# A change to a kernel

A Trainium2 kernel in Tile. Each change is traced through the code before it is run; then its result is given, and at the end why.

## The inputs

From the reference program:

~~~python
D_MODEL = 1024
BATCH = 1
SEQ = 512
DEPTH = 2
GRID_W = 64
CTX_LEN = 256
HEAD_DIM = 64
BRANCH_W = 256
N_BRANCH = 4
A_Q_HEADS = 4
A_KV_HEADS = 2
D_Q_HEADS = 4
D_KV_HEADS = 2
FNET_GROUPS = 4
SGU_GROUPS = 4
GROUP_W = 64
CHUNK = 128
Q_BLOCK = 128
WINDOW = 128
ROPE_BASE = 10000.0
EPS = 1e-6
KV_W = 128
IN_SIZES = (BRANCH_W, KV_W, KV_W, BRANCH_W,
            BRANCH_W, KV_W, KV_W, BRANCH_W,
            BRANCH_W, BRANCH_W,
            BRANCH_W, BRANCH_W, BRANCH_W)
IN_W = 9 * BRANCH_W + 4 * KV_W
kernel_name = "hybrid_prefix_dit_block"
_drawn_inputs = setup_inputs
def setup_inputs(seed: int = 0) -> dict:
    key = jax.random.key(seed)
    ks = jax.random.split(key, 24)
    f32 = jnp.float32
    nrm = lambda k, shape, s: jax.random.normal(k, shape, f32) * s
    return {
        'x': nrm(ks[0], (BATCH, SEQ, D_MODEL), 1.0),
        'c': nrm(ks[1], (BATCH, D_MODEL), 1.0),
        'ctx': nrm(ks[2], (BATCH, CTX_LEN, D_MODEL), 1.0),
        'c_ctx': nrm(ks[3], (D_MODEL,), 1.0),
        'norm_w': 1.0 + nrm(ks[4], (DEPTH, D_MODEL), 0.02),
        'w_ada': nrm(ks[5], (DEPTH, D_MODEL, 3 * D_MODEL), 0.5 * D_MODEL ** -0.5),
        'b_ada': nrm(ks[6], (DEPTH, 3 * D_MODEL), 0.02),
        'w_in': nrm(ks[7], (DEPTH, D_MODEL, IN_W), D_MODEL ** -0.5),
        'qn_a': 1.0 + nrm(ks[8], (DEPTH, HEAD_DIM), 0.02),
        'kn_a': 1.0 + nrm(ks[9], (DEPTH, HEAD_DIM), 0.02),
        'qn_d': 1.0 + nrm(ks[10], (DEPTH, HEAD_DIM), 0.02),
        'kn_d': 1.0 + nrm(ks[11], (DEPTH, HEAD_DIM), 0.02),
        'sink_d': nrm(ks[12], (DEPTH, D_Q_HEADS), 0.5),
        'w_fnet': nrm(ks[13], (DEPTH, FNET_GROUPS, GROUP_W, GROUP_W), GROUP_W ** -0.5),
        'w_sp': nrm(ks[14], (DEPTH, SGU_GROUPS, CHUNK, CHUNK), CHUNK ** -0.5),
        'b_sp': 1.0 + nrm(ks[15], (DEPTH, SGU_GROUPS, CHUNK), 0.02),
        'w_br': nrm(ks[16], (DEPTH, N_BRANCH, BRANCH_W, D_MODEL), BRANCH_W ** -0.5),
        'w_merge': nrm(ks[17], (DEPTH, D_MODEL, N_BRANCH * D_MODEL), D_MODEL ** -0.5),
        'b_merge': nrm(ks[18], (DEPTH, N_BRANCH * D_MODEL), 0.02),
        'w_out': nrm(ks[19], (DEPTH, D_MODEL, D_MODEL), D_MODEL ** -0.5),
    }
def setup_inputs(seed=0):
    import zlib
    import numpy as np
    out = dict(_drawn_inputs(seed))
    spreads = {}
    factors = {'ctx': 5.779,
     'norm_w': 8.0,
     'b_ada': 3.632,
     'qn_a': 8.0,
     'kn_a': 8.0,
     'qn_d': 8.0,
     'kn_d': 8.0,
     'sink_d': 8.0,
     'b_sp': 8.0,
     'b_merge': 8.0}
    for name, (base, spread) in spreads.items():
        noise = np.random.default_rng([zlib.crc32(name.encode()), seed]).standard_normal(out[name].shape)
        drawn = base * np.exp(spread * noise) if base else spread * noise
        out[name] = jnp.asarray(drawn.astype(out[name].dtype))
    for name, factor in factors.items():
        out[name] = (out[name] * factor).astype(out[name].dtype)
    return out
~~~

## The kernel

This version passes the check below. Parts that the changes do not touch are left out, as marked.

~~~python
import numpy as np
import concourse.bass as bass
from concourse import mybir
dt = mybir.dt
F32 = dt.float32
F32R = dt.float32r
BF16 = dt.bfloat16
AF = mybir.ActivationFunctionType
ALU = mybir.AluOpType
AX = mybir.AxisListType
P = 128
D = 1024
KT = 8
NL = 512
NC = 256
NT = NL + NC
DEPTH = 2
EPS = 1e-6
NEG = -1.0e30
(B_K1, B_K2, B_QA1, B_QA2, B_V0, B_V1, B_QD1, B_QD2, B_AZ, B_DZ, B_CV0, B_CV1,
 B_CU, B_CZ, B_BF, B_BZ) = (0, 1, 2, 3, 4, 5, 6, 7, 8, 10, 12, 13, 14, 16, 18, 20)
NBLK = 22
R_A, R_D, R_B, R_C = 0, 1, 2, 3
S_BADA, S_NORM, S_BM, S_QK, S_SINK, S_N = 0, 24, 32, 64, 70, 74
C_COS, C_SIN, C_ID, C_BONE, C_CC, C_SC, C_N = (0, 512, 1024, 1152, 1280, 1408, 1536)
def hybrid_trunk(tc, xt, cv, win, wm, wo, wada, sm, bsp, wsp, wfn, kc, kmask, dfl, dfc, out):
    nc = tc.nc
    V = nc.vector
    A = nc.scalar
    G = nc.gpsimd
    T = nc.tensor
    from contextlib import ExitStack
    with ExitStack() as es:
        def pool(name, bufs, space=bass.MemoryType.SB):
            return es.enter_context(tc.tile_pool(name=name, bufs=bufs, space=space))
        pc = pool("const", 1)
        ph = pool("h", 16)
        pk = pool("k", 10)
        pq = pool("q", 4)
        pm = pool("m", 8)
        pz = pool("z", 4)
        py = pool("yb", 8)
        ps = pool("sc", 5)
        pw = pool("w", 3)
        pg = pool("small", 8)
        pp = pool("psum", 4, bass.MemoryType.PSUM)
        pps = pool("psum_s", 1, bass.MemoryType.PSUM)
        ppt = pool("psum_t", 2, bass.MemoryType.PSUM)
        pd = pool("dram", 1, bass.MemoryType.DRAM)
        def mm_tile(n, name):
            t = pp.tile([P, 512], F32, name=name, tag="mm")
            return t[:, :n]
        def sc(name, n=NT, dtype=F32):
            t = ps.tile([P, NT], dtype, name=name, tag="sc")
            return t[:, :n] if n != NT else t
        def mt(name, dtype=F32):
            return pm.tile([P, NT], dtype, name=name, tag="m")
        def small(name, n=1):
            t = pg.tile([P, 8], F32, name=name, tag="small")
            return t[:, :n]
        k = pc.tile([P, C_N], F32, name="kconst")
        nc.scalar.dma_start(k, kc)
        cos, sin = k[:, C_COS:C_COS + NL], k[:, C_SIN:C_SIN + NL]
        ident = k[:, C_ID:C_ID + P]
        bone = k[:, C_BONE:C_BONE + P]
        kb = pc.tile([P, 3 * P], BF16, name="kbf")
# ... lines 67 to 71 left out
        ones = pc.tile([P, P], F32, name="ones")
# ... lines 73 to 75 left out
        craw = pc.tile([P, KT, 2], F32, name="craw")
        nc.scalar.dma_start(craw, cv)
        cth = pc.tile([P, KT, 2], F32, name="cth")
        A.activation(cth, craw, AF.Tanh, scale=0.5)
        V.tensor_scalar(cth, cth, 0.5, 0.5, op0=ALU.mult, op1=ALU.add)
        cpad = pc.tile([P, KT, 32], F32, name="cpad")
        V.memset(cpad, 0.0)
        V.tensor_mul(cpad[:, :, 0:2], cth, craw)
        x2d = pd.tile([P, KT, NT], F32, name="x2d")
        cnt = [0]
        def wsplit(src, n, name):
            raw = pw.tile([P, 640], F32, name=f"wr_{name}", tag="wraw", bufs=2)
            nc.sync.dma_start(raw[:, :n], src)
            hi = pw.tile([P, 640], F32R, name=f"wh_{name}", tag="whi")
            lo = pw.tile([P, 640], F32R, name=f"wl_{name}", tag="wlo", bufs=2)
            A.copy(hi[:, :n], raw[:, :n])
            cnt[0] += 1
            eng = V if cnt[0] % 2 else G
            eng.tensor_sub(lo[:, :n], raw[:, :n], hi[:, :n].bitcast(F32))
            return hi, lo
        def mm3(ps_l, ps_c, wh, wl, xh, xl, first, last):
            for dst, c0, c1 in ((ps_l, 0, NL), (ps_c, NL, NT)):
                if dst is None:
                    continue
                T.matmul(dst, wh, xh[:, c0:c1], start=first, stop=False)
                T.matmul(dst, wh, xl[:, c0:c1], start=False, stop=False)
            for dst, c0, c1 in ((ps_l, 0, NL), (ps_c, NL, NT)):
                if dst is None:
                    continue
                T.matmul(dst, wl, xh[:, c0:c1], start=False, stop=last)
        def split(full, w, n0=0, hname="", pl=None, eng=None):
            hi, lo = pl(hname + "h"), pl(hname + "l")
            A.copy(hi[:, n0:w], full[:, n0:w])
            (eng or G).tensor_sub(lo[:, n0:w], full[:, n0:w], hi[:, n0:w].bitcast(F32))
            return hi, lo
        def rsqrt(dst, src_ps, n, scale, tmp):
            for pst, c0, c1 in src_ps:
                V.tensor_scalar(tmp[:, c0:c1], pst, scale, EPS, op0=ALU.mult, op1=ALU.add)
            c0, c1 = src_ps[0][1], src_ps[-1][2]
            A.activation(dst[:, c0:c1], tmp[:, c0:c1], AF.Abs_reciprocal_sqrt)
            return c0, c1
        def newton(y, v, t, c0, c1):
            A.activation(t[:, c0:c1], y[:, c0:c1], AF.Square)
            V.scalar_tensor_tensor(out=t[:, c0:c1], in0=t[:, c0:c1], scalar=-0.5,
                                   in1=v[:, c0:c1], op0=ALU.mult, op1=ALU.mult)
            V.scalar_tensor_tensor(out=y[:, c0:c1], in0=t[:, c0:c1], scalar=1.5,
                                   in1=y[:, c0:c1], op0=ALU.add, op1=ALU.mult)
        xin = None
        for l in range(DEPTH):
            last = l == DEPTH - 1
            W = NT if not last else NL
            smt = pc.tile([P, S_N], F32, name=f"sm{l}")
            nc.scalar.dma_start(smt, sm[l])
            bmh = pc.tile([P, 32], F32, name=f"bmh{l}")
            V.tensor_scalar(bmh, smt[:, S_BM:S_BM + 32], 0.5, None, op0=ALU.mult)
            nsink = pc.tile([P, 4], F32, name=f"ns{l}")
            V.tensor_scalar(nsink, smt[:, S_SINK:S_SINK + 4], -1.0, None, op0=ALU.mult)
            mod = pc.tile([P, 24, 2], F32, name=f"mod{l}")
            def ada(jb):
                acc = mm_tile(512, f"ada{l}_{jb}")
                for kk in range(KT):
                    w = pw.tile([P, 640], F32, name=f"aw{l}_{jb}_{kk}", tag="wraw", bufs=2)
                    nc.sync.dma_start(w[:, :512], wada[l, jb, kk])
                    g = 32 * (kk % 4)
                    T.matmul(acc[g:g + 32, :], cpad[:, kk, :], w[:, :512],
                             start=(kk < 4), stop=(kk >= 4), tile_position=(0, g))
                asb = sc(f"asb{l}_{jb}", 512)
                V.tensor_copy(asb, acc)
                tp = ppt.tile([P, 512], F32, name=f"atp{l}_{jb}", tag="t")
                for i in range(4):
                    T.transpose(tp[:, i * P:(i + 1) * P], asb[:, i * P:(i + 1) * P], ident)
                red = small(f"ared{l}_{jb}", 8)
                V.tensor_reduce(out=red.rearrange("p (i v) -> p i v", v=2),
                                in_=tp.rearrange("p (i g c) -> p i c g", g=4, c=32)[:, :, 0:2, :],
                                op=ALU.add, axis=AX.X)
                V.tensor_tensor(out=mod[:, 4 * jb:4 * jb + 4, :],
                                in0=red.rearrange("p (i v) -> p i v", v=2),
                                in1=smt[:, S_BADA + 4 * jb:S_BADA + 4 * jb + 4].unsqueeze(2).to_broadcast([P, 4, 2]),
                                op=ALU.add)
            amul = pc.tile([P, KT, 2], F32, name=f"amul{l}")
            def mk_a(h):
                s = slice(4 * h, 4 * h + 4)
                V.scalar_tensor_tensor(
                    out=amul[:, s, :], in0=mod[:, 8 + 4 * h:12 + 4 * h, :], scalar=1.0,
                    in1=smt[:, S_NORM + 4 * h:S_NORM + 4 * h + 4].unsqueeze(2).to_broadcast([P, 4, 2]),
                    op0=ALU.add, op1=ALU.mult)
            if l == 0:
# ... lines 163 to 168 left out
            for kk in range(KT):
                if kk == 0:
                    acc = pk.tile([P, NT], F32, name=f"sq{l}_{kk}", tag="k")
# ... lines 172 to 179 left out
            rv = pk.tile([P, NT], F32, name=f"rv{l}", tag="k")
            rr = pk.tile([P, NT], F32, name=f"rr{l}", tag="k")
            rt = pk.tile([P, NT], F32, name=f"rt{l}", tag="k")
            c0, c1 = rsqrt(rr, [(nl_ps, 0, NL), (nc_ps, NL, NT)], NT, 1.0 / D, rv)
            newton(rr, rv, rt, c0, c1)
            hh, hl = [], []
            for half in range(2):
                if l == 0:
                    ada(half)
                    ada(2 + half)
                else:
                    ada(half)
                    ada(2 + half)
                mk_a(half)
                for kk in range(4 * half, 4 * half + 4):
                    t = sc(f"hx{l}_{kk}")
                    V.tensor_mul(t, xin[kk], rr)
                    hi = ph.tile([P, NT], F32R, name=f"hh{l}_{kk}", tag="h")
                    lo = ph.tile([P, NT], F32R, name=f"hl{l}_{kk}", tag="h")
# ... lines 199 to 204 left out
                    hl.append(lo)
            def proj(b, name, ctx=True, lat=True):
                pl_ = mm_tile(NL, f"pl_{name}{l}") if lat else None
                pcx = mm_tile(NC, f"pc_{name}{l}") if ctx else None
                for half in range(2):
                    wh, wl = wsplit(win[l, b, :, half * 512:half * 512 + 512], 512, f"{name}{l}_{half}")
                    for i in range(4):
                        kk = half * 4 + i
                        mm3(pl_, pcx, wh[:, i * P:(i + 1) * P], wl[:, i * P:(i + 1) * P],
                            hh[kk], hl[kk], kk == 0, kk == KT - 1)
                r = []
                if lat:
                    r.append((pl_, 0, NL))
                if ctx:
                    r.append((pcx, NL, NT))
                return r
            def vproj(b0, name, ntok):
                accs = [pp.tile([P, 2, 256], F32, name=f"v_{name}{l}_{i}", tag="mm")
# ... lines 223 to 239 left out
            def rope(p1, p2, col, name, rope_lat=True):
                c0, c1 = p1[0][1], p1[-1][2]
                cs = slice(c0, c1)
                s1, s2 = mt(f"s1{name}"), mt(f"s2{name}")
                t1, t2 = mt(f"t1{name}"), mt(f"t2{name}")
                for (pa, q0, q1), (pb, _, _) in zip(p1, p2):
                    A.activation(t1[:, q0:q1], pa, AF.Copy, scale=smt[:, col:col + 1])
                    A.activation(s1[:, q0:q1], pa, AF.Square)
                    A.activation(t2[:, q0:q1], pb, AF.Copy, scale=smt[:, col + 1:col + 2])
                    A.activation(s2[:, q0:q1], pb, AF.Square)
                G.tensor_add(s1[:, cs], s1[:, cs], s2[:, cs])
                ss = []
                for (_, q0, q1) in p1:
                    st = mm_tile(q1 - q0, f"ss{name}{q0}")
                    T.matmul(st, bone, s1[:, q0:q1], start=True, stop=True)
                    ss.append((st, q0, q1))
                r = mt(f"r{name}")
                rsqrt(r, ss, None, 1.0 / 64, s2)
                newton(r, s2, s1, c0, c1)
                V.tensor_mul(t1[:, cs], t1[:, cs], r[:, cs])
                G.tensor_mul(t2[:, cs], t2[:, cs], r[:, cs])
                L = slice(0, NL)
                V.tensor_mul(s1[:, L], t1[:, L], sin)
                G.tensor_mul(s2[:, L], t2[:, L], sin)
                V.tensor_mul(t1[:, L], t1[:, L], cos)
                V.tensor_mul(r[:, L], t2[:, L], cos)
                V.tensor_sub(t1[:, L], t1[:, L], s2[:, L])
                V.tensor_add(t2[:, L], s1[:, L], r[:, L])
                o = []
                for i, t in enumerate((t1, t2)):
                    hi, lo = mt(f"yh{i}{name}", F32R), sc(f"yl{i}{name}", dtype=F32R)
                    A.copy(hi[:, cs], t[:, cs])
                    V.tensor_sub(lo[:, cs], t[:, cs], hi[:, cs].bitcast(F32))
                    o.append((hi, lo))
                return o, cs
            def stack_q(yy, cs, name):
                tiles = []
                for kv in range(2):
                    qt_ = pq.tile([P, 2, NT], F32R, name=f"qs{name}{kv}", tag="q")
                    for hh_ in range(2):
                        h = 2 * kv + hh_
                        for half in range(2):
                            for part in range(2):
                                nc.sync.dma_start(
                                    qt_[64 * part + 32 * half:64 * part + 32 * half + 32, hh_, cs].bitcast(F32),
                                    yy[half][part][32 * h:32 * h + 32, cs].bitcast(F32))
                    tiles.append(qt_)
                return tiles
            def stack_k(yy, cs, br, name):
                res = []
                for kv in range(2):
                    pair = []
                    for part in range(2):
                        kt_ = pk.tile([P, NT], F32R, name=f"ks{name}{kv}{part}", tag="k")
# ... lines 294 to 306 left out
            KS = [stack_k(yk, csk, 0, "a" + nm), stack_k(yk, csk, 1, "d" + nm)]
# ... lines 308 to 310 left out
            QA = stack_q(yq, csq, "a" + nm)
            va = vproj(B_V0, "v", 6)
            vt = []
            for i in range(2):
                vt.append(pk.tile([P, 3, 256], F32, name=f"vt{l}_{i}", tag="k"))
            for t in range(6):
                A.copy(vt[t // 3][:, t % 3, :], va[t // 2][:, t % 2, :])
            def vtile(t, br, kv):
                return vt[t // 3][:, t % 3, br * P + kv * 64: br * P + kv * 64 + 64]
            def zproj(b, name):
                res = []
                for kk in range(2):
                    z = proj(b + kk, f"{name}{kk}", ctx=not last)
                    th = sc(f"th{name}{kk}{l}")
                    zt = pz.tile([P, NT], F32, name=f"z{name}{kk}{l}", tag="z")
                    for pst, q0, q1 in z:
                        A.activation(th[:, q0:q1], pst, AF.Tanh, scale=0.5)
                        V.scalar_tensor_tensor(out=zt[:, q0:q1], in0=th[:, q0:q1], scalar=1.0,
                                               in1=pst, op0=ALU.add, op1=ALU.mult)
                    res.append(zt)
                return res
            def ytile(nm_):
                return py.tile([P, NT], F32R, name=nm_, tag="yb")
            def finish(o_parts, zt, name):
                f = sc(f"yf{name}")
                for ap, q0, q1 in o_parts:
                    V.scalar_tensor_tensor(out=f[:, q0:q1], in0=ap, scalar=0.5, in1=zt[:, q0:q1],
                                           op0=ALU.mult, op1=ALU.mult)
                return split(f, W, 0, f"yb{name}", ytile)
            def attend(br, kv, QS, zt):
                kp = KS[br][kv]
                o_l = mm_tile(NL, f"ol{br}{kv}{l}")
                o_c = mm_tile(NC, f"oc{br}{kv}{l}") if not last else None
                for qt_ in range(W // P):
                    lat = qt_ < 4
                    pts = []
                    for hh_ in range(2):
                        h = 2 * kv + hh_
                        tagn = f"{br}{h}{qt_}{l}"
                        s = pps.tile([P, 1024], F32, name=f"s{tagn}", tag="s")
                        qap = QS[kv][:, hh_, qt_ * P:(qt_ + 1) * P]
                        if not lat:
                            k0, kts = 512, [4, 5]
                            T.matmul(s[:, 512:768], qap, kp[0][:, NL:NT], start=True, stop=False)
# ... lines 355 to 379 left out
                        mx = small(f"mx{tagn}")
                        V.reduce_max(out=mx, in_=sv, axis=AX.X)
                        ng = small(f"ng{tagn}")
                        if br == 0:
                            V.tensor_scalar(ng, mx, -0.125, None, op0=ALU.mult)
                        else:
                            V.tensor_scalar(ng, mx, -0.125, nsink[:, h:h + 1], op0=ALU.mult, op1=ALU.min)
                        p = sc(f"p{tagn}")
                        sm_ = small(f"su{tagn}")
                        A.activation(p[:, :nk], sv, AF.Exp, bias=ng, scale=0.125, accum_out=sm_)
                        if br == 1:
                            e = small(f"es{tagn}")
                            A.activation(e, smt[:, S_SINK + h:S_SINK + h + 1], AF.Exp, bias=ng)
                            V.tensor_add(sm_, sm_, e)
                        rs = small(f"rs{tagn}")
                        V.reciprocal(rs, sm_)
                        V.tensor_scalar(p[:, :nk], p[:, :nk], rs, None, op0=ALU.mult)
                        pt = sc(f"pt{tagn}")
                        for g0 in range(0, len(kts), 3):
                            g1 = min(len(kts), g0 + 3)
                            tp = ppt.tile([P, 512], F32, name=f"tp{tagn}{g0}", tag="t")
                            for i in range(g0, g1):
                                T.transpose(tp[:, (i - g0) * P:(i - g0 + 1) * P],
                                            p[:, i * P:(i + 1) * P], ident)
                            if g0 == 0:
                                V.tensor_copy(pt[:, g0 * P:g1 * P], tp[:, :(g1 - g0) * P])
                            else:
                                A.copy(pt[:, g0 * P:g1 * P], tp[:, :(g1 - g0) * P])
                        pts.append(pt)
                    dst = o_l[:, qt_ * P:(qt_ + 1) * P] if lat else o_c[:, (qt_ - 4) * P:(qt_ - 3) * P]
                    for i, kt_ in enumerate(kts):
                        for hh_ in range(2):
                            T.matmul(dst[64 * hh_:64 * hh_ + 64, :], vtile(kt_, br, kv),
                                     pts[hh_][:, i * P:(i + 1) * P], start=(i == 0),
                                     stop=(i == len(kts) - 1), tile_position=(0, 64 * hh_))
                parts = [(o_l, 0, NL)]
                if not last:
                    parts.append((o_c, NL, NT))
                return finish(parts, zt, f"{br}{kv}{l}")
            def run_attn(br, QS, z):
                return [attend(br, kv, QS, z[kv]) for kv in range(2)]
            M = [None] * KT
            MH, ML = [None] * KT, [None] * KT
            def merge(r, yb, first, final):
                for j in range(KT):
                    g_l = mm_tile(NL, f"gl{l}{r}{j}")
                    g_c = mm_tile(NC, f"gc{l}{r}{j}") if not last else None
                    y_l = mm_tile(NL, f"yl{l}{r}{j}")
                    y_c = mm_tile(NC, f"yc{l}{r}{j}") if not last else None
                    for half in range(2):
                        wh, wl = wsplit(wm[l, r, j, :, half * 640:half * 640 + 640], 640,
                                        f"m{l}{r}{j}{half}")
                        for i in range(5):
                            kk = half * 5 + i
                            a, b = wh[:, i * P:(i + 1) * P], wl[:, i * P:(i + 1) * P]
                            if kk < KT:
                                mm3(g_l, g_c, a, b, hh[kk], hl[kk], kk == 0, kk == KT - 1)
                            else:
                                mm3(y_l, y_c, a, b, yb[kk - KT][0], yb[kk - KT][1], kk == KT, kk == KT + 1)
                    g = sc(f"g{l}{r}{j}")
                    if first:
                        M[j] = mt(f"M{l}{j}")
                        dst = M[j]
                    else:
                        dst = g
                    segs = [(g_l, y_l, 0, NL)] + ([(g_c, y_c, NL, NT)] if not last else [])
                    for gp, yp, q0, q1 in segs:
                        A.activation(g[:, q0:q1], gp, AF.Tanh, scale=0.5,
                                     bias=bmh[:, r * 8 + j:r * 8 + j + 1])
                        V.scalar_tensor_tensor(out=dst[:, q0:q1], in0=g[:, q0:q1], scalar=1.0, in1=yp,
                                               op0=ALU.add, op1=ALU.mult)
                    if not first:
                        (V if final else G).tensor_add(M[j][:, :W], M[j][:, :W], g[:, :W])
                    if final:
                        hi = pk.tile([P, NT], F32R, name=f"MH{l}{j}", tag="k")
                        if j % 2 == 0:
                            mlp = pq.tile([P, 2, NT], F32R, name=f"ML{l}{j}", tag="q")
                        lo = mlp[:, j % 2, :]
                        A.activation(hi[:, :W], M[j][:, :W], AF.Copy, scale=0.5)
                        V.scalar_tensor_tensor(out=lo[:, :W], in0=M[j][:, :W], scalar=0.5,
                                               in1=hi[:, :W].bitcast(F32), op0=ALU.mult, op1=ALU.subtract)
                        MH[j], ML[j] = hi, lo
            az = zproj(B_AZ, "a")
            pq1 = proj(B_QD1, "qd1", ctx=not last)
            pq2 = proj(B_QD2, "qd2", ctx=not last)
            yq, csq = rope(pq1, pq2, S_QK + 2, "qd" + nm)
            QD = stack_q(yq, csq, "d" + nm)
            yb_a = run_attn(0, QA, az)
            dz = zproj(B_DZ, "d")
            yb_d = run_attn(1, QD, dz)
            merge(R_A, yb_a, True, False)
            merge(R_D, yb_d, False, False)
            wspt = sc(f"wsp{l}", 512)
            nc.scalar.dma_start(wspt, wsp[l])
            bspt = sc(f"bsp{l}", 256)
            nc.scalar.dma_start(bspt, bsp[l])
            u = pq.tile([P, 2, NT], F32, name=f"u{l}", tag="q")
            for kk in range(2):
                for pst, q0, q1 in proj(B_CU + kk, f"cu{kk}", ctx=not last):
                    A.activation(u[:, kk, q0:q1], pst, AF.Gelu)
            ntok = W // P
            vps = vproj(B_CV0, "cv", ntok)
            vg = pq.tile([P, 6, 256], F32, name=f"vg{l}", tag="q")
            for t in range(ntok):
                A.activation(vg[:, t, :], vps[t // 2][:, t % 2, :], AF.Gelu)
            cz = zproj(B_CZ, "c")
            yb_c = []
            for kk in range(2):
                sp_l = mm_tile(NL, f"spl{l}{kk}")
                sp_c = mm_tile(NC, f"spc{l}{kk}") if not last else None
                for t in range(ntok):
                    dst = sp_l[:, t * P:(t + 1) * P] if t < 4 else sp_c[:, (t - 4) * P:(t - 3) * P]
# ... lines 492 to 498 left out
                for pst, q0, q1 in segs:
                    nch = (q1 - q0) // P
                    V.tensor_tensor(out=o[:, q0:q1].rearrange("p (m q) -> p m q", q=P),
                                    in0=pst.rearrange("p (m q) -> p m q", q=P),
                                    in1=bspt[:, kk * P:(kk + 1) * P].unsqueeze(1).to_broadcast([P, nch, P]),
                                    op=ALU.add)
                G.tensor_mul(o[:, :W], o[:, :W], u[:, kk, :W])
                yb_c.append(finish([(o[:, :W], 0, W)], cz[kk], f"2{kk}{l}"))
            merge(R_C, yb_c, False, False)
            gcs = []
            for kk in range(2):
                wf = sc(f"wf{l}{kk}", P)
                nc.scalar.dma_start(wf, wfn[l, kk])
                gp = mm_tile(2 * P, f"gcs{l}{kk}")
                T.matmul(gp[:, :P], cc2, wf, start=True, stop=True)
                T.matmul(gp[:, P:], sc2, wf, start=True, stop=True)
                gt = pc.tile([P, 2 * P], F32, name=f"gt{l}{kk}", tag=f"gt{kk}")
                V.tensor_copy(gt, gp)
                gcs.append(gt)
            bf = pq.tile([P, 2, NT], F32, name=f"bf{l}", tag="q")
            for kk in range(2):
                for pst, q0, q1 in proj(B_BF + kk, f"bf{kk}", ctx=not last):
                    A.copy(bf[:, kk, q0:q1], pst)
            bz = zproj(B_BZ, "b")
            ys = []
            for t in range(ntok):
                yp = pp.tile([P, 2, 256], F32, name=f"yp{l}{t}", tag="mm")
                for kk in range(2):
                    T.matmul(yp[:, kk, :], bf[:, kk, t * P:(t + 1) * P], gcs[kk], start=True, stop=True)
                y = pk.tile([P, 2, 256], F32, name=f"ys{l}{t}", tag="k")
                V.tensor_copy(y, yp)
                ys.append(y)
            o_parts = [[], []]
            for tab, t0, nm_, n, q0 in ((dfl, 0, 4, NL, 0), (dfc, 4, 2, NC, NL)):
                if last and t0:
                    continue
                accs = [mm_tile(n, f"df{l}{q0}{kk}") for kk in range(2)]
                for m in range(nm_):
                    for f in range(2):
                        tb = sc(f"tab{l}{q0}{m}{f}", n)
                        nc.scalar.dma_start(tb, tab[m, f])
                        for kk in range(2):
                            T.matmul(accs[kk], ys[t0 + m][:, kk, f * P:(f + 1) * P], tb,
                                     start=(m == 0 and f == 0), stop=(m == nm_ - 1 and f == 1))
                for kk in range(2):
                    o_parts[kk].append((accs[kk], q0, q0 + n))
            yb_b = [finish(o_parts[kk], bz[kk], f"3{kk}{l}") for kk in range(2)]
            ada(4)
            ada(5)
            merge(R_B, yb_b, False, True)
            xnew = []
            for i in range(KT):
                pl_ = mm_tile(NL, f"ow{l}{i}")
                pcx = mm_tile(NC, f"ox{l}{i}") if not last else None
                for half in range(2):
                    wh, wl = wsplit(wo[l, i, :, half * 512:half * 512 + 512], 512, f"o{l}{i}{half}")
# ... lines 555 to 560 left out
                xn = ph.tile([P, NT], F32, name=f"xn{l}{i}", tag="h") if not last else xr
# ... lines 562 to 571 left out
def _shape_constants():
# ... lines 573 to 580 left out
    kc[:, C_COS:C_COS + NL] = np.tile(np.cos(ang), (4, 1))
    kc[:, C_SIN:C_SIN + NL] = np.tile(np.sin(ang), (4, 1))
# ... lines 583 to 588 left out
    th = 2 * np.pi * ((c[:, None] * c[None, :]) % 64) / 64
    kc[:, C_CC:C_CC + P] = np.kron(np.eye(2), np.cos(th))
    kc[:, C_SC:C_SC + P] = np.kron(np.eye(2), np.sin(th))
    def dft(n):
        m = np.arange(n)
        th = 2 * np.pi * ((m[:, None] * m[None, :]) % n) / n
        s = 1.0 / np.sqrt(n * 64.0)
        tab = np.stack([np.cos(th) * s, -np.sin(th) * s], 0)
        return np.ascontiguousarray(tab.reshape(2, n // P, P, n).transpose(1, 0, 2, 3)).astype(f)
    return kc, kmask, dft(NL), dft(NC)
def _layouts(x, c, ctx, c_ctx, norm_w, w_ada, b_ada, w_in, qn_a, kn_a, qn_d, kn_d, sink_d,
             w_fnet, w_sp, b_sp, w_br, w_merge, b_merge, w_out):
    f = np.float32
    L = DEPTH
# ... lines 603 to 606 left out
    d2 = d1 + 16
    def heads(off, n, dims):
        return np.concatenate([off + 64 * h + dims for h in range(n)])
    aq, ak, av, az, dq, dk, dv, dz, bf, bz, cu, cvv, cz = np.cumsum(
# ... lines 611 to 625 left out
    for b, ci in ((B_V0, np.concatenate([av + r, dv + r])), (B_CV0, cvv + np.arange(256))):
        w = w_in[:, :, ci].reshape(L, 2, 4, P, 256).transpose(0, 1, 3, 2, 4)
        win[:, b:b + 2] = w.reshape(L, 2, P, 1024)
    g = w_merge.reshape(L, KT, P, 4, KT, P).transpose(0, 3, 4, 2, 1, 5)
    y = w_br.reshape(L, 4, 2, P, KT, P).transpose(0, 1, 4, 3, 2, 5)
    wm = np.concatenate([g, y], 4).reshape(L, 4, KT, P, 1280)
    wo = w_out.reshape(L, KT, P, KT, P).transpose(0, 3, 2, 1, 4).reshape(L, KT, P, 1024)
    wada = w_ada.reshape(L, KT, P, 6, 512).transpose(0, 3, 1, 2, 4)
    sm = np.zeros((L, P, S_N), f)
    sm[:, :, S_BADA:S_BADA + 24] = b_ada.reshape(L, 24, P).transpose(0, 2, 1)
    sm[:, :, S_NORM:S_NORM + 8] = norm_w.reshape(L, 8, P).transpose(0, 2, 1)
    sm[:, :, S_BM:S_BM + 32] = b_merge.reshape(L, 32, P).transpose(0, 2, 1)
    for i, (w, dd) in enumerate(((qn_a, d1), (qn_a, d2), (qn_d, d1), (qn_d, d2))):
        sm[:, :, S_QK + i] = np.tile(w[:, dd], (1, 4))
    for i, dd in enumerate((d1, d2)):
        sm[:, :, S_QK + 4 + i] = np.concatenate([np.tile(kn_a[:, dd], (1, 2)),
                                                 np.tile(kn_d[:, dd], (1, 2))], 1)
    sm[:, :, S_SINK:S_SINK + 4] = sink_d[:, None, :]
    bsp = np.repeat(b_sp, 64, axis=1).reshape(L, 2, P, P).transpose(0, 2, 1, 3).reshape(L, P, 256)
    wsp = w_sp.transpose(0, 3, 1, 2).reshape(L, P, 512)
    wfn = np.zeros((L, 2, P, P), f)
    for kk in range(2):
# ... lines 648 to 652 left out
_ORDER = ["xt", "cv", "win", "wm", "wo", "wada", "sm", "bsp", "wsp", "wfn", "kc", "kmask", "dfl", "dfc"]
def kernel(**inputs):
# ... lines 655 to 660 left out
    for name in _ORDER:
        a = np.ascontiguousarray(arrs[name])
        arrays[f"in_{name}_dram"] = a
        args.append(nc.dram_tensor(f"in_{name}_dram", a.shape, mybir.dt.from_np(a.dtype),
                                   kind="ExternalInput").ap())
    args.append(nc.dram_tensor("out_0_dram", (P, KT, NL), F32, kind="ExternalOutput").ap())
# ... lines 667 to 672 left out
~~~

## The check

Each version is built for the chip and then run in the instruction-level simulator with its race detector on. The run must end, and the outputs must be finite and agree with the reference within bounds. A version can fail by a data race, a semaphore race, a deadlock, NaN or inf, wrong values, a read of memory that it has not written, or a refusal by the build. The simulator fills memory that was never written with NaN and refuses most reads of bytes that still belong to an earlier tile. Tile gives a tile its slot at its first write; tiles of one tag take their slots in the order in which the code first writes them, while other ready work may be reordered; a deadlock over slots is found when the kernel is built.

## Change 1, to the kernel above

~~~diff
--- before.py
+++ after.py
@@ -40,11 +40,13 @@
         pm = pool("m", 8)
         pz = pool("z", 4)
         py = pool("yb", 8)
-        ps = pool("sc", 5)
+        ps = pool("sc", 3)
+        ppb = pool("p", 3)
         pw = pool("w", 3)
         pg = pool("small", 8)
-        pp = pool("psum", 4, bass.MemoryType.PSUM)
+        pp = pool("psum", 3, bass.MemoryType.PSUM)
         pps = pool("psum_s", 1, bass.MemoryType.PSUM)
+        ppo = pool("psum_o", 1, bass.MemoryType.PSUM)
         ppt = pool("psum_t", 2, bass.MemoryType.PSUM)
         pd = pool("dram", 1, bass.MemoryType.DRAM)
         def mm_tile(n, name):
@@ -93,16 +95,16 @@
             eng = V if cnt[0] % 2 else G
             eng.tensor_sub(lo[:, :n], raw[:, :n], hi[:, :n].bitcast(F32))
             return hi, lo
-        def mm3(ps_l, ps_c, wh, wl, xh, xl, first, last):
+        def mm3(ps_l, ps_c, wh, wl, xh, xl, first, last, cfirst=True, clast=True):
             for dst, c0, c1 in ((ps_l, 0, NL), (ps_c, NL, NT)):
                 if dst is None:
                     continue
-                T.matmul(dst, wh, xh[:, c0:c1], start=first, stop=False)
+                T.matmul(dst, wh, xh[:, c0:c1], start=first and (c0 == 0 or cfirst), stop=False)
                 T.matmul(dst, wh, xl[:, c0:c1], start=False, stop=False)
             for dst, c0, c1 in ((ps_l, 0, NL), (ps_c, NL, NT)):
                 if dst is None:
                     continue
-                T.matmul(dst, wl, xh[:, c0:c1], start=False, stop=last)
+                T.matmul(dst, wl, xh[:, c0:c1], start=False, stop=last and (c0 == 0 or clast))
         def split(full, w, n0=0, hname="", pl=None, eng=None):
             hi, lo = pl(hname + "h"), pl(hname + "l")
             A.copy(hi[:, n0:w], full[:, n0:w])
@@ -120,38 +122,48 @@
                                    in1=v[:, c0:c1], op0=ALU.mult, op1=ALU.mult)
             V.scalar_tensor_tensor(out=y[:, c0:c1], in0=t[:, c0:c1], scalar=1.5,
                                    in1=y[:, c0:c1], op0=ALU.add, op1=ALU.mult)
+        def ada(la, jb, wide=False):
+            acc = mm_tile(512, f"ada{la}_{jb}")
+            chunks = ((0, 3), (3, 6), (6, 8)) if wide else [(i, i + 1) for i in range(KT)]
+            for k0, k1 in chunks:
+                if wide:
+                    w = pq.tile([P, 3, 512], F32, name=f"aw{la}_{jb}_{k0}", tag="q")
+                    nc.sync.dma_start(w[:, :k1 - k0], wada[la, jb, :, k0:k1])
+                else:
+                    w = pw.tile([P, 1, 512], F32, name=f"aw{la}_{jb}_{k0}", tag="wraw", bufs=2)
+                    nc.sync.dma_start(w, wada[la, jb, :, k0:k1])
+                for kk in range(k0, k1):
+                    g = 32 * (kk % 4)
+                    T.matmul(acc[g:g + 32, :], cpad[:, kk, :], w[:, kk - k0],
+                             start=(kk < 4), stop=(kk >= 4), tile_position=(0, g))
+            asb = sc(f"asb{la}_{jb}", 512)
+            V.tensor_copy(asb, acc)
+            tp = ppt.tile([P, 512], F32, name=f"atp{la}_{jb}", tag="t")
+            for i in range(4):
+                T.transpose(tp[:, i * P:(i + 1) * P], asb[:, i * P:(i + 1) * P], ident)
+            red = small(f"ared{la}_{jb}", 8)
+            V.tensor_reduce(out=red.rearrange("p (i v) -> p i v", v=2),
+                            in_=tp.rearrange("p (i g c) -> p i c g", g=4, c=32)[:, :, 0:2, :],
+                            op=ALU.add, axis=AX.X)
+            bada = smts[la][:, S_BADA + 4 * jb:S_BADA + 4 * jb + 4]
+            V.tensor_tensor(out=mods[la][:, 4 * jb:4 * jb + 4, :],
+                            in0=red.rearrange("p (i v) -> p i v", v=2),
+                            in1=bada.unsqueeze(2).to_broadcast([P, 4, 2]), op=ALU.add)
+        smts, mods = [], []
+        for l in range(DEPTH):
+            smt = pc.tile([P, S_N], F32, name=f"sm{l}")
+            nc.scalar.dma_start(smt, sm[l])
+            smts.append(smt)
+            mods.append(pc.tile([P, 24, 2], F32, name=f"mod{l}"))
         xin = None
         for l in range(DEPTH):
             last = l == DEPTH - 1
             W = NT if not last else NL
-            smt = pc.tile([P, S_N], F32, name=f"sm{l}")
-            nc.scalar.dma_start(smt, sm[l])
+            smt, mod = smts[l], mods[l]
             bmh = pc.tile([P, 32], F32, name=f"bmh{l}")
             V.tensor_scalar(bmh, smt[:, S_BM:S_BM + 32], 0.5, None, op0=ALU.mult)
             nsink = pc.tile([P, 4], F32, name=f"ns{l}")
             V.tensor_scalar(nsink, smt[:, S_SINK:S_SINK + 4], -1.0, None, op0=ALU.mult)
-            mod = pc.tile([P, 24, 2], F32, name=f"mod{l}")
-            def ada(jb):
-                acc = mm_tile(512, f"ada{l}_{jb}")
-                for kk in range(KT):
-                    w = pw.tile([P, 640], F32, name=f"aw{l}_{jb}_{kk}", tag="wraw", bufs=2)
-                    nc.sync.dma_start(w[:, :512], wada[l, jb, kk])
-                    g = 32 * (kk % 4)
-                    T.matmul(acc[g:g + 32, :], cpad[:, kk, :], w[:, :512],
-                             start=(kk < 4), stop=(kk >= 4), tile_position=(0, g))
-                asb = sc(f"asb{l}_{jb}", 512)
-                V.tensor_copy(asb, acc)
-                tp = ppt.tile([P, 512], F32, name=f"atp{l}_{jb}", tag="t")
-                for i in range(4):
-                    T.transpose(tp[:, i * P:(i + 1) * P], asb[:, i * P:(i + 1) * P], ident)
-                red = small(f"ared{l}_{jb}", 8)
-                V.tensor_reduce(out=red.rearrange("p (i v) -> p i v", v=2),
-                                in_=tp.rearrange("p (i g c) -> p i c g", g=4, c=32)[:, :, 0:2, :],
-                                op=ALU.add, axis=AX.X)
-                V.tensor_tensor(out=mod[:, 4 * jb:4 * jb + 4, :],
-                                in0=red.rearrange("p (i v) -> p i v", v=2),
-                                in1=smt[:, S_BADA + 4 * jb:S_BADA + 4 * jb + 4].unsqueeze(2).to_broadcast([P, 4, 2]),
-                                op=ALU.add)
             amul = pc.tile([P, KT, 2], F32, name=f"amul{l}")
             def mk_a(h):
                 s = slice(4 * h, 4 * h + 4)
@@ -185,11 +197,8 @@
             hh, hl = [], []
             for half in range(2):
                 if l == 0:
-                    ada(half)
-                    ada(2 + half)
-                else:
-                    ada(half)
-                    ada(2 + half)
+                    ada(0, half, True)
+                    ada(0, 2 + half, True)
                 mk_a(half)
                 for kk in range(4 * half, 4 * half + 4):
                     t = sc(f"hx{l}_{kk}")
@@ -321,11 +330,10 @@
                 res = []
                 for kk in range(2):
                     z = proj(b + kk, f"{name}{kk}", ctx=not last)
-                    th = sc(f"th{name}{kk}{l}")
                     zt = pz.tile([P, NT], F32, name=f"z{name}{kk}{l}", tag="z")
                     for pst, q0, q1 in z:
-                        A.activation(th[:, q0:q1], pst, AF.Tanh, scale=0.5)
-                        V.scalar_tensor_tensor(out=zt[:, q0:q1], in0=th[:, q0:q1], scalar=1.0,
+                        A.activation(zt[:, q0:q1], pst, AF.Tanh, scale=0.5)
+                        V.scalar_tensor_tensor(out=zt[:, q0:q1], in0=zt[:, q0:q1], scalar=1.0,
                                                in1=pst, op0=ALU.add, op1=ALU.mult)
                     res.append(zt)
                 return res
@@ -339,10 +347,12 @@
                 return split(f, W, 0, f"yb{name}", ytile)
             def attend(br, kv, QS, zt):
                 kp = KS[br][kv]
-                o_l = mm_tile(NL, f"ol{br}{kv}{l}")
-                o_c = mm_tile(NC, f"oc{br}{kv}{l}") if not last else None
+                f = sc(f"yf{br}{kv}{l}")
+                o = None
                 for qt_ in range(W // P):
                     lat = qt_ < 4
+                    if qt_ in (0, 4):
+                        o = ppo.tile([P, 512], F32, name=f"o{br}{kv}{qt_}{l}", tag="o")
                     pts = []
                     for hh_ in range(2):
                         h = 2 * kv + hh_
@@ -384,7 +394,7 @@
                             V.tensor_scalar(ng, mx, -0.125, None, op0=ALU.mult)
                         else:
                             V.tensor_scalar(ng, mx, -0.125, nsink[:, h:h + 1], op0=ALU.mult, op1=ALU.min)
-                        p = sc(f"p{tagn}")
+                        p = ppb.tile([P, NT], F32, name=f"p{tagn}", tag="p")
                         sm_ = small(f"su{tagn}")
                         A.activation(p[:, :nk], sv, AF.Exp, bias=ng, scale=0.125, accum_out=sm_)
                         if br == 1:
@@ -394,7 +404,7 @@
                         rs = small(f"rs{tagn}")
                         V.reciprocal(rs, sm_)
                         V.tensor_scalar(p[:, :nk], p[:, :nk], rs, None, op0=ALU.mult)
-                        pt = sc(f"pt{tagn}")
+                        pt = ppb.tile([P, NT], F32, name=f"pt{tagn}", tag="p")
                         for g0 in range(0, len(kts), 3):
                             g1 = min(len(kts), g0 + 3)
                             tp = ppt.tile([P, 512], F32, name=f"tp{tagn}{g0}", tag="t")
@@ -406,16 +416,17 @@
                             else:
                                 A.copy(pt[:, g0 * P:g1 * P], tp[:, :(g1 - g0) * P])
                         pts.append(pt)
-                    dst = o_l[:, qt_ * P:(qt_ + 1) * P] if lat else o_c[:, (qt_ - 4) * P:(qt_ - 3) * P]
+                    dst = o[:, (qt_ % 4) * P:(qt_ % 4 + 1) * P]
                     for i, kt_ in enumerate(kts):
                         for hh_ in range(2):
                             T.matmul(dst[64 * hh_:64 * hh_ + 64, :], vtile(kt_, br, kv),
                                      pts[hh_][:, i * P:(i + 1) * P], start=(i == 0),
                                      stop=(i == len(kts) - 1), tile_position=(0, 64 * hh_))
-                parts = [(o_l, 0, NL)]
-                if not last:
-                    parts.append((o_c, NL, NT))
-                return finish(parts, zt, f"{br}{kv}{l}")
+                    if qt_ in (3, 5):
+                        q0, q1 = (0, NL) if lat else (NL, NT)
+                        V.scalar_tensor_tensor(out=f[:, q0:q1], in0=o[:, :q1 - q0], scalar=0.5,
+                                               in1=zt[:, q0:q1], op0=ALU.mult, op1=ALU.mult)
+                return split(f, W, 0, f"yb{br}{kv}{l}", ytile)
             def run_attn(br, QS, z):
                 return [attend(br, kv, QS, z[kv]) for kv in range(2)]
             M = [None] * KT
@@ -423,9 +434,9 @@
             def merge(r, yb, first, final):
                 for j in range(KT):
                     g_l = mm_tile(NL, f"gl{l}{r}{j}")
-                    g_c = mm_tile(NC, f"gc{l}{r}{j}") if not last else None
                     y_l = mm_tile(NL, f"yl{l}{r}{j}")
-                    y_c = mm_tile(NC, f"yc{l}{r}{j}") if not last else None
+                    gyc = mm_tile(NL, f"gc{l}{r}{j}") if not last else None
+                    g_c, y_c = (gyc[:, :NC], gyc[:, NC:]) if not last else (None, None)
                     for half in range(2):
                         wh, wl = wsplit(wm[l, r, j, :, half * 640:half * 640 + 640], 640,
                                         f"m{l}{r}{j}{half}")
@@ -433,16 +444,16 @@
                             kk = half * 5 + i
                             a, b = wh[:, i * P:(i + 1) * P], wl[:, i * P:(i + 1) * P]
                             if kk < KT:
-                                mm3(g_l, g_c, a, b, hh[kk], hl[kk], kk == 0, kk == KT - 1)
+                                mm3(g_l, g_c, a, b, hh[kk], hl[kk], kk == 0, kk == KT - 1, True, False)
                             else:
-                                mm3(y_l, y_c, a, b, yb[kk - KT][0], yb[kk - KT][1], kk == KT, kk == KT + 1)
+                                mm3(y_l, y_c, a, b, yb[kk - KT][0], yb[kk - KT][1], kk == KT, kk == KT + 1, False)
                     g = sc(f"g{l}{r}{j}")
                     if first:
                         M[j] = mt(f"M{l}{j}")
                         dst = M[j]
                     else:
                         dst = g
-                    segs = [(g_l, y_l, 0, NL)] + ([(g_c, y_c, NL, NT)] if not last else [])
+                    segs = ([(g_c, y_c, NL, NT)] if not last else []) + [(g_l, y_l, 0, NL)]
                     for gp, yp, q0, q1 in segs:
                         A.activation(g[:, q0:q1], gp, AF.Tanh, scale=0.5,
                                      bias=bmh[:, r * 8 + j:r * 8 + j + 1])
@@ -459,20 +470,6 @@
                         V.scalar_tensor_tensor(out=lo[:, :W], in0=M[j][:, :W], scalar=0.5,
                                                in1=hi[:, :W].bitcast(F32), op0=ALU.mult, op1=ALU.subtract)
                         MH[j], ML[j] = hi, lo
-            az = zproj(B_AZ, "a")
-            pq1 = proj(B_QD1, "qd1", ctx=not last)
-            pq2 = proj(B_QD2, "qd2", ctx=not last)
-            yq, csq = rope(pq1, pq2, S_QK + 2, "qd" + nm)
-            QD = stack_q(yq, csq, "d" + nm)
-            yb_a = run_attn(0, QA, az)
-            dz = zproj(B_DZ, "d")
-            yb_d = run_attn(1, QD, dz)
-            merge(R_A, yb_a, True, False)
-            merge(R_D, yb_d, False, False)
-            wspt = sc(f"wsp{l}", 512)
-            nc.scalar.dma_start(wspt, wsp[l])
-            bspt = sc(f"bsp{l}", 256)
-            nc.scalar.dma_start(bspt, bsp[l])
             u = pq.tile([P, 2, NT], F32, name=f"u{l}", tag="q")
             for kk in range(2):
                 for pst, q0, q1 in proj(B_CU + kk, f"cu{kk}", ctx=not last):
@@ -482,6 +479,11 @@
             vg = pq.tile([P, 6, 256], F32, name=f"vg{l}", tag="q")
             for t in range(ntok):
                 A.activation(vg[:, t, :], vps[t // 2][:, t % 2, :], AF.Gelu)
+            prio_a = tc.tile_snap_priority()
+            wb = py.tile([P, NT], F32, name=f"wsp{l}", tag="yb")
+            wspt, bspt = wb[:, :512], wb[:, 512:]
+            nc.scalar.dma_start(wspt, wsp[l])
+            nc.scalar.dma_start(bspt, bsp[l])
             cz = zproj(B_CZ, "c")
             yb_c = []
             for kk in range(2):
@@ -504,15 +506,28 @@
                                     op=ALU.add)
                 G.tensor_mul(o[:, :W], o[:, :W], u[:, kk, :W])
                 yb_c.append(finish([(o[:, :W], 0, W)], cz[kk], f"2{kk}{l}"))
-            merge(R_C, yb_c, False, False)
+            pq1 = proj(B_QD1, "qd1", ctx=not last)
+            pq2 = proj(B_QD2, "qd2", ctx=not last)
+            yq, csq = rope(pq1, pq2, S_QK + 2, "qd" + nm)
+            QD = stack_q(yq, csq, "d" + nm)
+            az = zproj(B_AZ, "a")
+            with tc.high_priority(offset=tc.tile_snap_priority() - prio_a):
+                yb_a = run_attn(0, QA, az)
+            prio_d = tc.tile_snap_priority()
+            dz = zproj(B_DZ, "d")
+            with tc.high_priority(offset=tc.tile_snap_priority() - prio_a):
+                yb_d = run_attn(1, QD, dz)
+            merge(R_C, yb_c, True, False)
+            merge(R_A, yb_a, False, False)
             gcs = []
+            gtile = pq.tile([P, 2, 2 * P], F32, name=f"gt{l}", tag="q")
             for kk in range(2):
                 wf = sc(f"wf{l}{kk}", P)
                 nc.scalar.dma_start(wf, wfn[l, kk])
                 gp = mm_tile(2 * P, f"gcs{l}{kk}")
                 T.matmul(gp[:, :P], cc2, wf, start=True, stop=True)
                 T.matmul(gp[:, P:], sc2, wf, start=True, stop=True)
-                gt = pc.tile([P, 2 * P], F32, name=f"gt{l}{kk}", tag=f"gt{kk}")
+                gt = gtile[:, kk, :]
                 V.tensor_copy(gt, gp)
                 gcs.append(gt)
             bf = pq.tile([P, 2, NT], F32, name=f"bf{l}", tag="q")
@@ -543,8 +558,12 @@
                 for kk in range(2):
                     o_parts[kk].append((accs[kk], q0, q0 + n))
             yb_b = [finish(o_parts[kk], bz[kk], f"3{kk}{l}") for kk in range(2)]
-            ada(4)
-            ada(5)
+            ada(l, 4)
+            ada(l, 5)
+            merge(R_D, yb_d, False, False)
+            if not last:
+                for jb in range(4):
+                    ada(1, jb)
             merge(R_B, yb_b, False, True)
             xnew = []
             for i in range(KT):
@@ -630,7 +649,7 @@
     y = w_br.reshape(L, 4, 2, P, KT, P).transpose(0, 1, 4, 3, 2, 5)
     wm = np.concatenate([g, y], 4).reshape(L, 4, KT, P, 1280)
     wo = w_out.reshape(L, KT, P, KT, P).transpose(0, 3, 2, 1, 4).reshape(L, KT, P, 1024)
-    wada = w_ada.reshape(L, KT, P, 6, 512).transpose(0, 3, 1, 2, 4)
+    wada = w_ada.reshape(L, KT, P, 6, 512).transpose(0, 3, 2, 1, 4)
     sm = np.zeros((L, P, S_N), f)
     sm[:, :, S_BADA:S_BADA + 24] = b_ada.reshape(L, 24, P).transpose(0, 2, 1)
     sm[:, :, S_NORM:S_NORM + 8] = norm_w.reshape(L, 8, P).transpose(0, 2, 1)
~~~

### Trace

1. Hunks in order.
 - `sc` goes from 5 to 3 slots. A new pool `p` has 3. `psum` (tag `mm`) goes from 4 to 3, and a new `psum_o` has 1.
 - `mm3` gains `cfirst` and `clast`, which touch the context half's start and stop.
 - `ada` moves out of the layer loop; with `wide` its weights come in tag `q` as `[P,3,512]`, otherwise in `wraw`. `smts` and `mods` are made before the loop.
 - `zproj` drops `th` and works in `zt`.
 - `attend` uses `ppo` for `o`, pool `p` for `p`/`pt`, and writes `f` itself.
 - `merge` puts `g_c` and `y_c` in one bank, `gyc`; `segs` is reversed.
 - Branch order becomes C, QD, A, D, then merges C, A, D, B. `wsp`/`bsp` sit in a `yb` tile, `gt` in a `q` tile. Two attention calls get a priority offset.
 - `ada(1, 0..3)` moves into layer 0. `wada` gets a new transpose.

2. Space. PSUM: 3 + 2 (`[P,1024]` F32) + 1 + 2 = 8 banks, the same 8 as 4 + 2 + 2.
 SBUF per partition, before, from printed tiles: h 49152, k 30720, q 24576, m 24576, z 12288, yb 24576, sc 15360, w 17920, small 256, printed const about 12096 (gt 2048 included); sum 211520.
 After: sc −6144, p +9216, gt −2048, giving 212544. The Trainium skill's SBUF page gives about 208 KiB usable, 212992. The printed tiles fit by a few hundred bytes; constants in the left-out lines are not known, so the sum cannot be completed.

3. `wada`. The reshape `(L,KT,P,6,512)` with transpose `(0,3,2,1,4)` gives `(L,6,P,KT,512)`. `wada[la, jb, :, k0:k1]` is `[P,n,512]`. Wide chunks are 0–3, 3–6, 6–8; the last writes `w[:, :2]` and reads `w[:, 0]` and `w[:, 1]`. Row `kk*128+p` still meets `cpad[:, kk, :]`. Values are right and no unwritten byte is read.

4. Does layer 1 find its modulation? `ada(1, jb)` for 0..3 writes `mods[1][:, 0:16]` in layer 0, and `ada(l, 4)`, `ada(l, 5)` write the rest in each layer. `mk_a` in layer 1 reads columns 8..15 of it, already written. Closed by `for jb in range(4): ada(1, jb)`.

5. `gyc`: do two groups in one bank destroy each other? `g_c` starts at kk=0 and clears the bits of the bank. `y_c` starts with `start=first and (c0 == 0 or cfirst)`, False, at kk=8. Its columns 256..511 have clear bits, so its first matmul overwrites and later ones add. This is the first idiom on the Trainium skill's PSUM page: one clearing matmul, disjoint columns. `clast=False` leaves the stop to `y_c`. Tile serializes the ScalarE and VectorE reads against the bank's matmuls.

6. Tag `yb`, 8 slots: `wb` 1, `yb_c` 4, `yb_a` 4 (`wb` ends with the kk=1 read of `bspt`). `yb_d` must await `merge(R_C)`, coded later. Is that a cycle? `f` of D holds two of the three `sc` slots; merge C's `g` takes the third, frees it per j, and needs only 3 `mm` banks, none held by attention now. The merge ends, `yb_c` is freed, `yb_d` gets its slots. `yb_b` takes those of `yb_a`. No cycle here.

7. Tag `q`, 4 slots: QA 2, `u`, `vg`; QD reuses `u` and `vg`, both finished in branch C. `gtile` and `bf` reuse QA. `ML` comes after all of these. Pool `p`: p0, pt0, p1, then pt1 in p0's slot; the output matmuls free both `pt`. These proceed.

8. Tag `mm` with 3 slots; each place that had four live tiles. `rope` takes `pq1` (2) and `pq2` (2). The fourth needs `pl_` of `pq1`, whose only readers are the activations into `t1` and `s1`; they need nothing of `pq2`, and `t1`, `s1` are the first of their rope in tag `m`. It is freed, so this place runs. `vproj` with 6 token tiles has `va[t // 2]`, 3 tiles. `merge` has 3.

9. The DFT in layer 0: `accs = [mm_tile(n, ...) for kk in range(2)]` runs once for `dfl`, once for `dfc`. Call the four tiles lat0, lat1, ctx0, ctx1. Their only readers are in `finish(o_parts[kk], ...)`, after both table loops. lat0, lat1 and ctx0 take the three slots; ctx1 needs lat0 or lat1 to be released. Can a read of lat0 move up, as in step 8?
 That read is `V.scalar_tensor_tensor(out=f[:, q0:q1], in0=ap, ...)`, and `f = sc(f"yf{name}")` is a tile of tag `sc`, first written there. In code order tag `sc` is written: 8 tables of `dfl` (4 × 2), 4 tables of `dfc` (2 × 2), then `f` of kk=0, then `f` of kk=1. So `f` cannot get its slot before the fourth `dfc` table has had one.

10. The `dfc` trips by hand, `sc` now 3 slots.
 - Trip m=0,f=0: `tb` takes a slot; the matmul into ctx0 runs; the one into ctx1 has no `mm` slot and waits, so this `tb` is not released.
 - Trip m=0,f=1: `tb` takes the second slot; its kk=1 matmul also targets ctx1, so it stays held.
 - Trip m=1,f=0: the third slot, held likewise.
 - Trip m=1,f=1: the fourth `tb` needs a slot; all three are held by tables that wait for ctx1.
 The loop of waits: ctx1 waits for lat0 or lat1; those wait for an `f`; `f` waits for the fourth `tb`; the fourth `tb` waits for an earlier `tb`; that one waits for ctx1.

11. Could anything else break it? The D attention's `f` tiles may leave `sc`, but even with all three slots free the count fails. `gp` and `yp` are `mm` tiles of earlier code; freeing them still leaves three for four. lat1 is read only into the second `f`, later in the tag. No priority offset covers these lines. The kernel before the change had four `mm` slots, so ctx1 never waited and the `sc` rotation never mattered. Layer 1 skips `dfc` (`if last and t0: continue`), but layer 0 runs it.

12. Rest. `zproj` in place: the tanh writes `zt` before the VectorE op reads it, same range, tracked by Tile. `prio_d` is unused. `wb` splits 512 + 256 = 768 columns, both DMAs before use. `merge(R_C, yb_c, True, False)` creates `M`, later merges add; each R index occurs once.

13. Weighing: the cycle of steps 9 and 10 holds on every schedule, since it rests on slot counts and the order of first writes in tag `sc`. The margin in step 2 is only possible trouble, in lines left out. The forecast is a deadlock over slots of `mm` and `sc` in layer 0's DFT, found while the kernel is built.

Verdict before the run: it deadlocks (chance of passing: 7 in 100).

### Result

The version deadlocked.

~~~text
DeadlockException: Deadlock detected!
Tile aw0_4_2_4959 (needed by I-4960, InstDMACopy from kernel.py::134) is waiting for a slot of tag 'wraw' of pool 'w' (bufs=2); all of that tag's slots are held by aw0_4_0_4953, aw0_4_1_4956.
Tile df05121_4921 (needed by I-4925, InstMatmult from kernel.py::556) is waiting for a slot of tag 'mm' of pool 'psum' (bufs=3); all of that tag's slots are held by df000_4886, df001_4887, df05120_4920.
Tile tab051211_4934 (needed by I-4935, InstDMACopy from kernel.py::554) is waiting for a slot of tag 'sc' of pool 'sc' (bufs=3); all of that tag's slots are held by tab051200_4922, tab051201_4926, tab051210_4930.
If the tiles on a line above must be live at the same time, raise bufs= for their tag or give some of them another tag.
  line 686, in kernel: with _tile.TileContext(nc) as tc:
~~~

## Trying a fix

Steps 9 and 10 found this. The `mm` line is ctx1, `df05121`, shut out by lat0, lat1 and ctx0 (`df000`, `df001`, `df05120`); the `sc` line is the fourth `dfc` table, `tab051211`, behind three tables. The `wraw` line follows: `ada(0, 4)` comes after ctx1 in `mm`.

~~~diff
--- before.py
+++ after.py
@@ -544,5 +544,5 @@
                 V.tensor_copy(y, yp)
                 ys.append(y)
-            o_parts = [[], []]
+            fb = [sc(f"yf3{kk}{l}") for kk in range(2)]
             for tab, t0, nm_, n, q0 in ((dfl, 0, 4, NL, 0), (dfc, 4, 2, NC, NL)):
                 if last and t0:
@@ -557,6 +557,7 @@
                                      start=(m == 0 and f == 0), stop=(m == nm_ - 1 and f == 1))
                 for kk in range(2):
-                    o_parts[kk].append((accs[kk], q0, q0 + n))
-            yb_b = [finish(o_parts[kk], bz[kk], f"3{kk}{l}") for kk in range(2)]
+                    V.scalar_tensor_tensor(out=fb[kk][:, q0:q0 + n], in0=accs[kk], scalar=0.5,
+                                           in1=bz[kk][:, q0:q0 + n], op0=ALU.mult, op1=ALU.mult)
+            yb_b = [split(fb[kk], W, 0, f"yb3{kk}{l}", ytile) for kk in range(2)]
             ada(l, 4)
             ada(l, 5)
~~~

Both latent accumulators are read before any `dfc` table in code order, so two `mm` slots come free for ctx0 and ctx1. The two `fb` tiles then hold two of three `sc` slots, and the tables rotate through the third. Their splits need `yb` slots freed by `merge(R_A)`, coded earlier. Slot counts and space stay as they were. What remains is a fault hidden by the deadlock, in values or in left-out lines; passing is the likelier outcome. Chance of passing: 82 in 100.

The patched version passed the check.

The pass confirms that reading `df000` and `df001` inside the loop lets the build finish, with outputs in bounds; the patched version was not run on a chip. It cures the fault with no slot added and every part of the change kept. The two `fb` tiles leave one `sc` slot to the `dfc` tables, so the next table's load cannot overlap the matmuls on the current one. No other printed place shows the same cycle.

## Why change 1 failed

The deciding rule is in the stated check: tiles of one tag are first written in code order. A reader placed earlier by the scheduler still cannot take its output's slot ahead of the tiles coded before it, so an accumulator read only into a late `sc` tile stays held while the tables before that tile wait. The kernel before the change was protected by `pool("psum", 4, ...)`, which held all four accumulators at once.

On a chip. The build stops while the instructions are being ordered, so no program exists and nothing reaches a chip.

The trace in hindsight. The forecast was right: steps 9 and 10 decided it and hold. Step 2's 12096 comes out of the printed constants when each tile is rounded up to 32 bytes, and 212544 leaves a few hundred bytes below about 208 KiB. The trace did not foresee the `wraw` line, which is a consequence: `ada(l, 4)` needs an `mm` tile after ctx1, so its weights pile up. Step 2 left its sum open over left-out constants. The patched version, which adds no tile and no slot, passed; so the space doubt closes, and the orders argued in steps 6, 7 and 8 were built without a deadlock. Step 12 named no second fault, and the run showed none.

To carry over. When a pool's `bufs` is cut, count the tiles live together at each place, and for a tile that must wait, follow the reader that would free a slot: if its own output is first written later in a tag that the waiting work also uses, and the waiting tiles coded before that output take up all the slots of that tag, the waits close.
